# A change to a kernel

A Trainium2 kernel in raw Bass. Each change is traced through the code before it is run; then its result is given, and at the end why.

## The inputs

From the reference program:

~~~python
D_MODEL = 2048
BATCH = 1
SEQ = 256
DEPTH = 1
N_META = 16
SSM_WIDTH = D_MODEL // 2
SSM_GROUP = 16
SSM_GROUPS = SSM_WIDTH // SSM_GROUP
SSM_STATE = 64
DT_MIN = 1e-3
DT_MAX = 1e-1
HEAD_DIM = 128
N_HEADS = (D_MODEL // 2) // HEAD_DIM
N_KV_HEADS = 2
ATTN_WIDTH = N_HEADS * HEAD_DIM
KV_WIDTH = N_KV_HEADS * HEAD_DIM
WINDOW = 128
BLOCK = 128
N_BRANCH = 2
IN_COLS = SSM_WIDTH + ATTN_WIDTH + 2 * KV_WIDTH + N_BRANCH * D_MODEL
PEER_HEADS = 8
PEER_KEYS = 128
PEER_N_EXPERTS = PEER_KEYS * PEER_KEYS
PEER_QDIM = 256
PEER_TOPK = 16
PEER_TOKEN_BLOCK = 256
NORM_EPS = 1e-6
NEG_INF = -1e30
kernel_name = "hybrid_s5_swa_peer_encoder"
_drawn_inputs = setup_inputs
def setup_inputs(seed: int = 0) -> dict:
    key = jax.random.key(seed)
    ks = jax.random.split(key, 28)
    f32 = jnp.float32
    def nrm(k, shape, scale):
        return jax.random.normal(k, shape, f32) * scale
    G, P, C = SSM_GROUPS, SSM_STATE, SSM_GROUP
    n = jnp.arange(P, dtype=f32)
    return {
        "x": nrm(ks[0], (BATCH, SEQ, D_MODEL), 1.0),
        "meta_tokens": nrm(ks[1], (N_META, D_MODEL), 1.0),
        "norm_mix": 1.0 + nrm(ks[2], (DEPTH, D_MODEL), 0.05),
        "w_in": nrm(ks[3], (DEPTH, D_MODEL, IN_COLS), D_MODEL ** -0.5),
        "b_gate": nrm(ks[4], (DEPTH, N_BRANCH * D_MODEL), 0.02),
        "ssm_lam_re": -0.5 + nrm(ks[5], (DEPTH, 2, G, P), 0.01),
        "ssm_lam_im": math.pi * n + nrm(ks[6], (DEPTH, 2, G, P), 0.01),
        "ssm_log_dt": jax.random.uniform(ks[7], (DEPTH, 2, G), f32, math.log(DT_MIN), math.log(DT_MAX)),
        "ssm_b_re": nrm(ks[8], (DEPTH, 2, G, P, C), (2.0 * C) ** -0.5),
        "ssm_b_im": nrm(ks[9], (DEPTH, 2, G, P, C), (2.0 * C) ** -0.5),
        "ssm_c_re": nrm(ks[10], (DEPTH, 2, G, C, P), 0.5),
        "ssm_c_im": nrm(ks[11], (DEPTH, 2, G, C, P), 0.5),
        "ssm_d": nrm(ks[12], (DEPTH, SSM_WIDTH), 1.0),
        "ssm_w_glu": nrm(ks[13], (DEPTH, SSM_WIDTH, SSM_WIDTH), SSM_WIDTH ** -0.5),
        "ssm_b_glu": nrm(ks[14], (DEPTH, SSM_WIDTH), 0.02),
        "attn_sink": nrm(ks[15], (DEPTH, N_HEADS), 1.0),
        "w_proj_ssm": nrm(ks[16], (DEPTH, SSM_WIDTH, D_MODEL), SSM_WIDTH ** -0.5),
        "w_proj_attn": nrm(ks[17], (DEPTH, ATTN_WIDTH, D_MODEL), ATTN_WIDTH ** -0.5),
        "w_out": nrm(ks[18], (DEPTH, D_MODEL, D_MODEL), D_MODEL ** -0.5),
        "norm_ffn": 1.0 + nrm(ks[19], (DEPTH, D_MODEL), 0.05),
        "peer_w_q": nrm(ks[20], (DEPTH, D_MODEL, PEER_HEADS * PEER_QDIM), D_MODEL ** -0.5),
        "peer_k1": nrm(ks[21], (DEPTH, PEER_HEADS, PEER_KEYS, PEER_QDIM // 2), (PEER_QDIM // 2) ** -0.5),
        "peer_k2": nrm(ks[22], (DEPTH, PEER_HEADS, PEER_KEYS, PEER_QDIM // 2), (PEER_QDIM // 2) ** -0.5),
        "peer_u": nrm(ks[23], (DEPTH, PEER_N_EXPERTS, D_MODEL), D_MODEL ** -0.5),
        "peer_v": nrm(ks[24], (DEPTH, PEER_N_EXPERTS, D_MODEL), 0.5),
        "norm_final": 1.0 + nrm(ks[25], (D_MODEL,), 0.05),
    }
def setup_inputs(seed=0):
    import zlib
    import numpy as np
    out = dict(_drawn_inputs(seed))
    spreads = {}
    factors = {'b_gate': 5.237, 'ssm_lam_re': 6.799, 'ssm_b_glu': 5.101, 'attn_sink': 5.299}
    for name, (base, spread) in spreads.items():
        noise = np.random.default_rng([zlib.crc32(name.encode()), seed]).standard_normal(out[name].shape)
        drawn = base * np.exp(spread * noise) if base else spread * noise
        out[name] = __import__('jax').numpy.asarray(drawn.astype(out[name].dtype))
    for name, factor in factors.items():
        out[name] = (out[name] * factor).astype(out[name].dtype)
    return out
~~~

## The kernel

This version passes the check below. Parts that the changes do not touch are left out, as marked.

~~~python
from contextlib import ExitStack
import concourse.bass as bass
from concourse import mybir
import numpy as np
F32 = mybir.dt.float32
F32R = mybir.dt.float32r
U32 = mybir.dt.uint32
ALU = mybir.AluOpType
ACT = mybir.ActivationFunctionType
AX_X = mybir.AxisListType.X
P = 128
D = 2048
KT = D // P
META, SEQ = 16, 256
L = META + SEQ
TT = SEQ // P
SSM_W, GROUPS, GC, ST = 1024, 64, 16, 64
CT = SSM_W // P
NST = 2 * GROUPS * ST // P
SPC = NST // CT
HEADS, KVH, HD = 8, 2, 128
WINDOW = 128
GATES = 2 * D // P
PH, NK, TOPK = 8, 128, 16
EPS = 1e-6
RING = 4
# ... lines 27 to 41 left out
H2 = L // 2
KEPT = SEQ // 2 + 1
WHOLE = 4
EARLY = 2
TURN = 3
PART = (KT - WHOLE) // 2
def build(nc, W, keys, par, bw, cw, meta, x, gffn, gfin, u_tab, v_tab, out):
    top = ExitStack()
    with top:
        def sem(name):
            return top.enter_context(nc.semaphore(name))
        def sbt(stack, name, shape, dt=F32):
            return stack.enter_context(nc.sbuf_tensor(name, shape, dt))
        def over(*tensors):
            with ExitStack() as its:
                got = [sbt(its, name, shape, F32R) for name, shape in tensors]
            return got
# ... lines 59 to 65 left out
        wh1, = over(("wh1", [P, 2, D]))
        ybH, yaH = over(("ybH", [P, HEADS, SEQ]), ("yaH", [P, CT, SEQ]))
# ... lines 68 to 71 left out
        mix = ExitStack()
        mH, = over(("mH", [P, KT, SEQ]))
        hH = sbt(mix, "hH", [P, KT, L], F32R)
# ... lines 75 to 109 stand in the diff
        tb = sbt(scan, "tb", [P, 2, 2, H2])
        ang = sbt(scan, "ang", [P, 2, 2, H2])
        trig = sbt(scan, "trig", [P, 2, 2, 2, H2])
        pa = sbt(scan, "pa", [P, 2, 2, H2])
# ... lines 114 to 120 stand in the diff
        post.close()
        mix.close()
        h2f = hs2[:, :, :].rearrange("p t d -> p (t d)")
        def in_hs2(at):
# ... lines 125 to 133 stand in the diff
        squares = [a[:, :, :].rearrange("p k t -> p (k t)") for a in (ybT, yT)]
        gt = gates[:, :].rearrange("p (b k t) -> p b k t", b=2, k=KT)
        exp_ = ExitStack()
        uv = sbt(exp_, "uv", [P, UV, 2, D])
        h2T = sbt(exp_, "h2T", [P, KT, SEQ])
# ... lines 139 to 141 left out
        qp = sbt(exp_, "qp", [P, 2, SEQ])
# ... lines 143 to 157 left out
        ps = top.enter_context(nc.psum_tensor("ps", [P, 8, 512], F32))
        def col(name, a=0, b=None):
            lo, hi = COLS[name]
            return prm[:, lo + a:hi if b is None else lo + b]
        ident = col("ident")
# ... lines 163 to 191 left out
        s_uk = sem("s_uk")
        s_vp, s_ve = sem("s_vp"), sem("s_ve")
        s_qT = [sem("s_qT0"), sem("s_qT1")]
# ... lines 195 to 201 stand in the diff
        s_cp = sem("s_cp")
        s_bt, s_bs, s_at = sem("s_bt"), sem("s_bs"), sem("s_at")
        s_acur, s_am, s_abm = sem("s_acur"), sem("s_am"), sem("s_abm")
        s_kb, s_kbs, s_eye = sem("s_kb"), sem("s_kbs"), sem("s_eye")
        s_bu = sem("s_bu")
        s_tb, s_abs, s_trg = sem("s_tb"), sem("s_abs"), sem("s_trg")
        s_ang = sem("s_ang")
        s_ab = sem("s_ab")
        s_gin = sem("s_gin")
        s_gst = sem("s_gst")
        s_oc, s_os = sem("s_oc"), sem("s_os")
# ... lines 213 to 247 left out
        PPL = SPC
        PPC = SPC // 2
# ... lines 250 to 257 left out
        def units(t):
            cc, way, jp = place(t)
# ... lines 260 to 263 left out
        def whole(T):
            at = (0, 2 * D - WHOLE * P, 4 * D - 2 * WHOLE * P, 4 * D - WHOLE * P)[T % RING]
# ... lines 266 to 276 left out
        def _(sp):
            def load_weights(n0, i):
                for s in range(RING):
                    sp.wait_ge(s_wdone, n0 + s + 1 + RING * i)
# ... lines 281 to 283 left out
            sp.dma_start(xs[0:META, TT, :], meta).then_inc(s_x[TT], 16)
            for t in range(TT):
                sp.dma_start(xn[:, t, :], x[t * P:(t + 1) * P, :]).then_inc(s_x[t], 16)
            sp.dma_start(prm[:, :], par).then_inc(s_par, 16)
            with sp.Fori(0, W_Q // RING) as i:
                load_weights(0, i)
            def whole_weights(T):
                sp.wait_ge(s_wdone, RING + (W_Q + T - RING + 1 if T >= RING else W_V if T < 2 else W_Q))
                sp.dma_start(whole(T).rearrange("p k c -> p (k c)"), W[W_Q + T, :, 2 * PART * P:] if T < HEADS else
# ... lines 293 to 300 stand in the diff
                    whole_weights(T)
            for T in range(HEADS + GATES - 2, HEADS + GATES):
                whole_weights(T)
            sp.wait_ge(s_wdone, RING + W_GLU)
            load_weights(W_GLU, 0)
            for t in range(TT):
                sp.dma_start(xn[:, t, :], x[t * P:(t + 1) * P, :]).then_inc(s_x[t], 16)
            with sp.Fori(1, (W_PQ - W_GLU) // RING + 1) as i:
                load_weights(W_GLU, i)
            sp.wait_ge(s_hs, 4 + TT * 4)
            sp.dma_start(keyt[:, :, :, :].rearrange("p h s n -> p (h s n)"), keys).then_inc(s_key, 16)
            sp.dma_start(gb[:, 0, :], gffn).then_inc(s_gbd, 16)
            sp.dma_start(gb[:, 1, :], gfin).then_inc(s_gfd, 16)
            with sp.Fori(0, (W_END - W_PQ) // RING - 1) as i:
                load_weights(W_PQ + RING, i)
            for t in range(TT):
                for c in range(2):
                    sp.wait_ge(s_fin, 2 * t + c + 1)
                    cols = slice(c * D // 2, (c + 1) * D // 2)
                    sp.dma_start(out[t * P:(t + 1) * P, cols], xn[:, t, cols]).then_inc(s_out, 16)
            sp.wait_ge(s_out, 2 * 16 * TT)
        @block.gpsimd
        def _(pool):
            pool.sem_inc(s_msum, 2)
            pool.wait_ge(s_high, 1)
            pool.tensor_tensor(low_ring[:, 0, :], ring[:, 0, :], high_slot(0), ALU.subtract).then_inc(s_first, 1)
# ... lines 327 to 329 left out
            pool.tensor_tensor(hX, hH[:, KT - WHOLE:KT, META:L], hL[:, KT - WHOLE:KT, META:L], ALU.add).then_inc(s_hf, 1)
            pool.tensor_copy(hLx[:, 0:KT - WHOLE, :], hL[:, 0:KT - WHOLE, META:L]).then_inc(s_hf, 1)
# ... lines 332 to 342 left out
            def rest_half(h):
                pool.wait_ge(s_gn, h + 1)
                pool.dma_start(gate_lo(h % 4), half_weights(h), accum_op=ALU.add).then_inc(s_ga[h % 4], 16)
# ... lines 346 to 357 left out
            for T in range(TT):
                with pool.Fori(0, PH // 2) as g:
                    for hh in range(2):
                        hd = T * PH + 2 * g + hh
                        pool.wait_ge(s_eid, hd + 1)
                        for j in range(TOPK):
                            m = hd * TOPK + j
                            s = j % UV
                            at = bass.IndirectOffsetOnAxis(ap=eid[:, hh, j:j + 1], axis=0)
                            pool.wait_ge(s_dot, m + 1)
                            pool.sem_inc(s_lone, 1)
                            pool.indirect_dma_start(uv[:, s, 0, :], None, u_tab, at).then_inc(s_u[s], 16)
                            pool.wait_ge(s_ex, m + 1)
                            pool.sem_inc(s_lone, 1)
                            pool.indirect_dma_start(uv[:, s, 1, :], None, v_tab, at).then_inc(s_vv[s], 16)
        @block.scalar
        def _(act):
            act.sem_inc(s_hT, 4)
            act.sem_inc(s_uk, 2)
# ... lines 377 to 383 left out
            def high(n, i=0, back=2):
# ... lines 385 to 387 left out
                nc.scalar.activation(high_slot(n), ring[:, n % RING, :], ACT.Copy).then_inc(s_high, 1)
# ... lines 389 to 391 left out
            nc.scalar.activation(squares[0][0:META, :], xs[0:META, TT, :], ACT.Square, accum_out=st[0:META, 1:2]).then_inc(s_sq, 1)
# ... lines 393 to 402 left out
            nc.scalar.activation(xs[0:META, TT, :], xs[0:META, TT, :], ACT.Copy, scale=st[0:META, 10:11]).then_inc(s_xsm, 1)
            high(0, back=None)
            for k in range(KT):
                act.wait_ge(s_tr, k + 1)
                nc.scalar.activation(hH[:, k, :], ps[:, k % 4, 0:L], ACT.Copy, scale=col("gmix", k, k + 1)).then_inc(s_hT, 1)
            high(1)
            def query_minus_high(h, half):
                use, q = divmod(2 * h + half, 4)
                act.wait_ge(s_gc[q], 16 * use + 16)
                nc.scalar.activation(gate_lo(q), gate_hi(q), ACT.Copy, scale=-1.0).then_inc(s_gn, 1)
# ... lines 413 to 419 stand in the diff
                    nc.scalar.activation(disc[:, 7, :], disc[:, 4, :], ACT.Sin, scale=TWO_PI / 2).then_inc(s_trig0, 1)
            for half in range(3):
                query_minus_high(0, half)
            for t in range(TT):
                act.wait_ge(s_vp, t + 1)
                nc.scalar.activation(vr[:, t, :], ps[:, 2 + t, 0:KVH * HD], ACT.Copy).then_inc(s_ve, 1)
            act.wait_ge(s_wdone, RING + W_Q)
            nc.scalar.activation(vm[:, :], ps[0:META, 4, 0:KVH * HD], ACT.Copy).then_inc(s_ve, 1)
            query_minus_high(0, 3)
            def queries(h):
# ... lines 430 to 432 left out
                nc.scalar.activation(qT[:, h % 2, :], ps[:, h % 2, 0:SEQ], ACT.Copy, scale=HD ** -0.5
                                     ).then_inc(s_qT[h % 2], 1)
                if h + 2 < HEADS + EARLY:
                    query_minus_high(h + 2, 0)
            def input_rows(b, cc):
# ... lines 438 to 453 stand in the diff
                    a = 2 * h + qb
                    act.wait_ge(s_nm, a + 1)
# ... lines 456 to 459 left out
                if h == TURN:
# ... lines 461 to 468 left out
            def turns(b, t):
# ... lines 470 to 474 left out
                at = units(t).start
# ... lines 476 to 481 left out
            def minus_high(b, t, half):
                use, q = gate_half(b, t, half)
                act.wait_ge(s_gc[q], 16 * use + 16)
                nc.scalar.activation(gate_lo(q), gate_hi(q), ACT.Copy, scale=-1.0).then_inc(s_gn, 1)
            def take_y(b, cc):
                ct = 2 * b + cc
                act.wait_ge(s_y, PPC * ct + PPC + PPL)
                for j in range(4):
                    for q in range(2):
                        at = 64 * (j % 2) + 32 * q
# ... lines 492 to 549 left out
            part = GATES * SEQ // CT
# ... lines 551 to 647 left out
        def _(dve):
# ... lines 649 to 660 left out
            def step(ins):
                n_v[0] += 1
                ins.then_inc(s_v, 1)
                dve.wait_ge(s_v, n_v[0])
# ... lines 665 to 671 left out
            def discretise():
# ... lines 673 to 718 left out
                yield step(nc.vector.tensor_scalar(d[20], d[12], 1.0, None, ALU.add))
                yield step(nc.vector.tensor_tensor(d[21], d[16], d[20], ALU.mult))
                yield step(nc.vector.tensor_tensor(d[22], d[18], d[13], ALU.mult))
                yield step(nc.vector.tensor_tensor(d[21], d[21], d[22], ALU.subtract))
                yield step(nc.vector.tensor_tensor(d[22], d[16], d[13], ALU.mult))
                yield step(nc.vector.tensor_tensor(d[23], d[18], d[20], ALU.mult))
                yield step(nc.vector.tensor_tensor(d[22], d[22], d[23], ALU.add))
# ... lines 726 to 733 stand in the diff
                step(nc.vector.tensor_tensor(ss, dst, dst, ALU.mult))
                step(nc.vector.tensor_tensor(ss, ss, v, ALU.mult))
                step(nc.vector.tensor_scalar(ss, ss, -0.5, 1.5, ALU.mult, ALU.add))
                step(nc.vector.tensor_tensor(dst, dst, ss, ALU.mult))
            def factors(a, b, g):
                dve.wait_ge(s_sq, 2 + g)
                nc.vector.tensor_scalar(st[:, 3 + a:3 + b], st[:, a:b], 1.0 / D, EPS, ALU.mult, ALU.add).then_inc(s_ms, 1)
# ... lines 741 to 750 left out
            for k in range(KT):
                dve.wait_ge(s_hT, 4 + k + 1)
                nc.vector.scalar_tensor_tensor(hL[:, k, :], ps[:, k % 4, 0:L], col("gmix", k, k + 1), hH[:, k, :],
                                               ALU.mult, ALU.subtract).then_inc(s_hL, 1)
# ... lines 755 to 762 left out
            def softmax_front(h, qb):
                a = 2 * h + qb
                dve.wait_ge(s_sc, a + 1)
                nc.vector.scalar_tensor_tensor(lg[:, qb, 0:L], alibi[:, qb, :], float(2.0 ** (-8.0 * (h + 1) / HEADS)),
                                               ps[:, 6 + qb, 0:L], ALU.mult, ALU.add).then_inc(s_lg, 1)
                nc.vector.tensor_copy(lg[:, qb, L:L + 1], col("sink", h, h + 1)).then_inc(s_lg, 1)
                dve.wait_ge(s_lg, 2 * a + 2)
                nc.vector.tensor_reduce(sm[:, qb, 0:1], lg[:, qb, :], AX_X, ALU.max, negate=True).then_inc(s_nm, 1)
            def softmax_back(h, qb):
# ... lines 772 to 775 left out
                nc.vector.tensor_scalar(pr[:, qb, 0:L], pr[:, qb, 0:L], sm[:, qb, 2:3], None, ALU.mult).then_inc(s_pn, 1)
            def weights_T(h, qb):
                a = 2 * h + qb
                dve.wait_ge(s_pt, a + 1)
                nc.vector.tensor_copy(pT[0:META, qb, 0:P], ps[0:META, 2 + qb, 0:P]).then_inc(s_pT, 1)
# ... lines 781 to 785 left out
            def scalars(b, cc):
                ct = 2 * b + cc
                dve.wait_ge(s_ye, ct + 1)
                nc.vector.tensor_copy(scur[:, cc].rearrange("p k i -> p (k i)"),
                                      scal[:, bass.ds(ct, 1), 0:NSCUR, :].rearrange("p a k i -> p (a k i)")).then_inc(s_scur, 1)
                nc.vector.tensor_copy(ucur[:, cc, :], flat(ukT[:, bass.ds(ct, 1), :])).then_inc(s_scur, 1)
                dve.wait_ge(s_scur, 2 * ct + 2)
            def four(ap):
                return ap.rearrange("p (j w o) -> p w j o", w=2, o=1).broadcast_to([P, 2, 4, 32])
# ... lines 795 to 823 stand in the diff
                kr, ki, kn = ((2, 3, 4), (6, 7, 8))[q]
                def co(k):
# ... lines 826 to 831 stand in the diff
                    dve.wait_ge(s_cp, 8 * ct + 4)
                for k, (c, of) in enumerate(((cre, kr), (cim, ki), (cre, kn), (cim, kr))):
                    nc.vector.tensor_tensor(cs[:, k], c, co(of), ALU.mult).then_inc(s_cpl, 1)
            def out_matrices(b, cc, q):
                ct = 2 * b + cc
                dve.wait_ge(s_cpl, 16 + 8 * ct + 4 * q + 4)
                if q == 0:
                    dve.wait_ge(s_y, PPC * ct + PPC)
                for r in range(2):
                    for way in range(2):
                        at = 32 * (q if way else 1 - q)
                        nc.vector.tensor_tensor(cp[:, cc, r, way::2, at:at + 32], cs[:, 2 * r, way::2, :], cs[:, 2 * r + 1, way::2, :],
                                                ALU.subtract).then_inc(s_cp, 1)
            dve.wait_ge(s_uk, 2 + W_V)
            dve.wait_ge(s_wdone, RING + W_Q)
            for j in range(4):
                nc.vector.tensor_copy(eye32[32 * j:32 * j + 32, :], ident[32 * j:32 * j + 32, 32 * j:32 * j + 32]).then_inc(s_eye, 1)
# ... lines 849 to 851 left out
            for h in range(HEADS):
# ... lines 853 to 865 left out
                elif h == TURN + 1:
                    stepped_inputs(0, 0)
                elif h == TURN + 2:
                    out_products(0, 0, 0)
                    out_matrices(0, 0, 0)
                elif h == TURN + 3:
                    out_products(0, 0, 1)
                    out_matrices(0, 0, 1)
            values(HEADS - 1, 1)
            def direct_terms(b, cc):
# ... lines 876 to 884 stand in the diff
                dve.wait_ge(s_tb, n + 1)
                nc.vector.scalar_tensor_tensor(ang[:, s, :, :], ang[:, s, :, :], MAGIC, tb[:, s, :, :],
                                               ALU.subtract, ALU.subtract).then_inc(s_ang, 1)
            def input_products(b, t):
                s, n = t % 2, PPL * b + t
                dve.wait_ge(s_trg, 2 * n + 6)
                dve.wait_ge(s_bu, n + 1 + PPL)
                dve.wait_ge(s_os, n + 2)
                bu = ps[:, 2:4, 0:2 * H2].rearrange("p u (r t) -> p u r t", r=2)
                def turn(k):
                    return trig[:, s, k, :, :].rearrange("p u (o t) -> p u o t", o=1).broadcast_to([P, 2, 2, H2])
                nc.vector.tensor_tensor(pa[:, :, :, :], bu, turn(0), ALU.mult).then_inc(s_ab, 1)
                nc.vector.tensor_tensor(pb[:, :, :, :], bu[:, :, ::-1, :], turn(1), ALU.mult).then_inc(s_ab, 1)
            def turned_inputs(b, t):
                n = PPL * b + t
                dve.wait_ge(s_ab, 2 * n + 4)
                nc.vector.tensor_tensor(pa[:, :, 0, :], pa[:, :, 0, :], pb[:, :, 0, :], ALU.add).then_inc(s_gin, 1)
                nc.vector.tensor_tensor(pa[:, :, 1, :], pa[:, :, 1, :], pb[:, :, 1, :], ALU.subtract).then_inc(s_gin, 1)
            def scans(b, t):
                n, cc = PPL * b + t, t // PPC
                at = units(t).start
# ... lines 906 to 911 left out
            def turned_back(b, t):
                s, n = t % 2, PPL * b + t
                kept, to = (slice(0, KEPT - 1), slice(1, KEPT)) if t % 2 else (slice(H2 - KEPT, H2), slice(0, KEPT))
                dve.wait_ge(s_gst, 4 * n + 4)
                dve.wait_ge(s_y, n - 1 + PPL)
                def turn(k):
                    return trig[:, s, k, :, kept].rearrange("p u (o t) -> p u o t", o=1).broadcast_to([P, 2, 2, kept.stop - kept.start])
                nc.vector.tensor_tensor(oc[:, s, :, :, to], turn(0), pa[:, :, :, kept], ALU.mult).then_inc(s_oc, 1)
                nc.vector.tensor_tensor(os_[:, s, :, :, to], turn(1), pa[:, :, :, kept], ALU.mult).then_inc(s_os, 1)
            def real_parts(b, t):
                s, n = t % 2, PPL * b + t
                dve.wait_ge(s_oc, n + 3)
                dve.wait_ge(s_os, n + 3)
                nc.vector.tensor_tensor(oc[:, s, :, 0, :], oc[:, s, :, 0, :], os_[:, s, :, 1, :], ALU.subtract
                                        ).then_inc(s_re, 1)
# ... lines 927 to 932 stand in the diff
                    turned_inputs(*behind(b, t, 2))
                    scans(*behind(b, t, 2))
            def scan_body(b, first=False, last=False):
                for t in range(PPL):
                    cc = t // PPC
                    ready = first and t < PPC
                    if t % PPC == 0:
# ... lines 940 to 948 left out
                    if t % PPC == 0:
# ... lines 950 to 952 left out
                    elif t % PPC == 1:
                        if not ready:
                            out_matrices(b, cc, 0)
                            out_products(b, cc, 1)
                    elif t % PPC == 2:
                        if not ready:
# ... lines 959 to 966 stand in the diff
            scan_body(BODIES - 1, last=True)
            for t in range(2):
# ... lines 969 to 972 left out
            nc.vector.tensor_tensor(ybL[:, :, :], ybT[:, :, :], ybH[:, :, :], ALU.subtract).then_inc(s_ybl, 1)
            dve.wait_ge(s_gel, 1)
            for m in range(CT):
                dve.wait_ge(s_sig, m + 1)
                nc.vector.tensor_tensor(fresh[:, m % 4, :], yT[:, m, :], qT[:, m % 2, :], ALU.mult).then_inc(s_gv, 1)
# ... lines 978 to 980 left out
                nc.vector.tensor_tensor(yaL[:, m, :], fresh[:, m % 4, :], yaH[:, m, :], ALU.subtract).then_inc(s_ya, 1)
                if m in (5, 6):
                    low(W_PROJ + m - 5)
            dve.wait_ge(s_sgg, CT)
# ... lines 985 to 993 left out
            for n in range(W_OUT, W_PQ):
                c, g = (n - W_OUT) // 4, (n - W_OUT) % 4
                if g == 3:
                    dve.wait_ge(s_wdone, RING + n + 1)
                    for T in range(TT):
                        if c == 0:
                            dve.wait_ge(s_x[T], 32)
                        nc.vector.tensor_tensor(hs2[:, T, 512 * c:512 * (c + 1)], ps[:, 2 * ((c + 1) % 2) + T, :],
                                                xn[:, T, 512 * c:512 * (c + 1)], ALU.add).then_inc(s_hs, 1)
# ... lines 1003 to 1009 left out
            nc.vector.tensor_scalar(st[:, 7:9], st[:, 0:2], 1.0 / D, EPS, ALU.mult, ALU.add).then_inc(s_ms2, 1)
# ... lines 1011 to 1021 left out
            def select(hd, hh):
# ... lines 1023 to 1034 left out
                def rows(ap):
# ... lines 1036 to 1102 left out
        def _(pe):
# ... lines 1104 to 1177 left out
            def values(h, qb):
# ... lines 1179 to 1186 left out
                nc.tensor.matmul(o, vm[:, kv], pT[0:META, qb, 0:P], start=False, stop=True).then_inc(s_av, 1)
            def half_tile(t, half, of, q, use):
# ... lines 1189 to 1195 left out
                for m in range(PART):
# ... lines 1197 to 1199 left out
                    ins = nc.tensor.matmul(dst, wl[:, m, :], hH[:, k, META:L], start=False, stop=(k == 2 * PART - 1))
# ... lines 1201 to 1205 left out
            def half_gate(b, t, half):
                use, q = gate_half(b, t, half)
                if half == 0:
                    pe.wait_ge(s_gs, SPC * b + t + 1)
# ... lines 1210 to 1233 stand in the diff
            queries(0, 0)
            queries(0, 1)
            for h in range(HEADS):
# ... lines 1237 to 1244 stand in the diff
                    input_turns(0, 0)
                queries(h + 1, 0)
                if h == TURN + 2:
                    pe.wait_ge(s_yb, 2 * h)
                    stepped_turns(0, 0)
                transposes(h, 0)
# ... lines 1251 to 1269 stand in the diff
            pe.wait_ge(s_yb, 2 * HEADS)
            pe.wait_ge(s_pT, 4 * HEADS)
            def state_inputs(b, t):
# ... lines 1273 to 1293 stand in the diff
                cc, way, jp = place(t)
                pe.wait_ge(s_re, n + 1)
                if t % PPC == 0:
                    pe.wait_ge(s_cp, 8 * (2 * b + cc) + 8)
                    pe.wait_ge(s_ye, 2 * b + cc + 1)
                if t % PPC == 1:
                    pe.wait_ge(s_kbs, 2 + 2 * b + cc + 1)
                for k, got in enumerate((oc[:, s, :, 0, :], oc[:, s, :, 1, :], os_[:, s, :, 0, :])):
                    for u in range(2):
                        j = 2 * jp + u
                        rhs = got[:, u, KEPT - 1::-1] if way else got[:, u, :]
                        ins = nc.tensor.matmul(ps[64 * u:64 * u + 64, 6 + cc, KEPT * jp:KEPT * (jp + 1)],
                                               cp[:, cc, min(k, 1), 2 * j + way, :], rhs,
                                               start=(way == 0 and k == 0), stop=(way == 1 and k == 2))
# ... lines 1308 to 1317 stand in the diff
                    cc = t // PPC
                    if first:
                        for g, half in FIRST_HALVES[t][0:1]:
                            half_gate(b, g, half)
                    else:
                        half_gate(*behind(b, t, LAG), 0)
                    if t >= 1 or not first:
                        state_inputs(*behind(b, t, 1))
# ... lines 1326 to 1332 stand in the diff
                        state_outputs(*behind(b, t, 3))
                    if first:
                        for g, half in FIRST_HALVES[t][1:]:
# ... lines 1336 to 1338 left out
            scan_body(0, first=True)
            with pe.Fori(1, BODIES - 1) as b:
                scan_body(b)
            scan_body(BODIES - 1, last=True)
# ... lines 1343 to 1351 left out
            pe.wait_ge(s_ab, 2 + NST)
# ... lines 1353 to 1359 left out
            pe.wait_ge(s_ya, CT)
            pe.wait_ge(s_ybl, 1)
            pe.wait_ge(s_gs, 2 + GATES)
            with pe.Fori(0, KT // 4) as i:
                for q in range(4):
# ... lines 1365 to 1368 left out
                    split_product(ps[:, q % 2, SEQ:2 * SEQ], W_PROJ + q, lambda k: ybH[:, k, :], lambda k: ybL[:, k, :],
                                  ks=range(HEADS), block0=CT, last=HEADS - 1).then_inc(s_wdone, 1)
# ... lines 1371 to 1377 left out
            for c in range(4):
                pe.wait_ge(s_hs, 2 * c + 2)
                for g in range(4):
# ... lines 1381 to 1385 left out
                    for k in range(4 * g, 4 * g + 4):
                        for T in range(TT):
                            dst, rows = ps[:, 2 * ((c + 1) % 2) + T, :], slice(T * P, (T + 1) * P)
# ... lines 1389 to 1468 left out
def lay_out(a):
# ... lines 1470 to 1474 left out
    def rows(w, c):
# ... lines 1476 to 1499 left out
        np.broadcast_to(np.arange(L, dtype=np.float32), (P, L)), np.eye(P, dtype=np.float32), alibi,
        np.broadcast_to(np.arange(TOPK, dtype=np.float32), (P, TOPK)), column(f("norm_ffn")[0], KT)], axis=1)
    bw = np.zeros((CT, SPC // 2, 2, GC, 2, 2, 2, ST), np.float32)
# ... lines 1503 to 1526 left out
~~~

## The check

Each version is built for the chip and then run in the instruction-level simulator with its race detector on. The run must end, and the outputs must be finite and agree with the reference within bounds. A version can fail by a data race, a semaphore race, a deadlock, NaN or inf, wrong values, a read of memory that it has not written, or a refusal by the build. The simulator fills memory that was never written with NaN and refuses most reads of bytes that still belong to an earlier tile. The race detector takes semaphore waits and drains, with what follows from them, as order. Queue order serves between TensorE's matmuls and transposes, except in the row-tile case below; on another engine it does not order a compute instruction's write after an earlier compute instruction's read, whatever the distance. It also counts as data races, when nothing orders them, two engines on one PSUM bank and 32-partition quadrant, reads included; two matmuls from different row tiles of one tiling mode into one bank and quadrant; and two Pool instructions in which different Q7 cores both read or both write the same 16 partitions, the cores being counted from each operand's start partition. A wait on an engine's compute instruction covers its earlier compute instructions. Most reads of SBUF or PSUM bytes last written under another tensor's name are refused, padding included.

## Change 1, to the kernel above

~~~diff
--- before.py
+++ after.py
@@ -75,35 +75,35 @@
         yaL, = over(("yaL", [P, CT, SEQ]))
         ukT = sbt(mix, "ukT", [P, 10, L])
         vm = sbt(mix, "vm", [META, KVH * HD])
+        with ExitStack() as its:
+            kinds1 = sbt(its, "kinds1", [P, 1024])
         vr = sbt(mix, "vr", [P, TT, KVH * HD])
+        qT = sbt(mix, "qT", [P, 2, SEQ])
         ybL, = over(("ybL", [P, HEADS, SEQ]))
         ybT = sbt(mix, "ybT", [P, HEADS, SEQ])
         yT = sbt(mix, "yT", [P, CT, SEQ])
         wh3, = over(("wh3", [P, 2, D]))
         gates = sbt(mix, "gates", [P, GATES * SEQ])
-        qT = sbt(mix, "qT", [P, 2, SEQ])
         uP = sbt(mix, "uP", [P, 2, 2, L], F32R)
         sm = sbt(mix, "sm", [P, 2, 4])
         scal = sbt(mix, "scal", [P, CT, NSC, SPC])
         scur = sbt(mix, "scur", [P, 2, NSCUR, SPC])
         acur = sbt(mix, "acur", [P, 2, SPC])
-        bs0 = sbt(mix, "bs0", [P, 2, 2, P])
         eye32 = sbt(mix, "eye32", [P, 32])
         ucur = sbt(mix, "ucur", [P, 2, L])
-        bwL, = over(("bwL", [P, 2, 2, 2, P]))
-        bwt = sbt(mix, "bwt", [P, 2, 2, 2, P])
+        bwt = sbt(mix, "bwt", [P, 2, 2, P])
         cwt = sbt(mix, "cwt", [P, 2, SPC, 2, 32])
         pre = ExitStack()
         hL = sbt(pre, "hL", [P, KT, L], F32R)
         pre.close()
         att = ExitStack()
-        sbt(att, "before_pr", [P, 2048 + 1024 + 2048 + 1024 + 128 + 2 * 544])
+        sbt(att, "before_pr", [P, 2048 + 2048 + 2048 + 1024 + 128 + 2 * 544])
         pr = sbt(att, "pr", [P, 2, L + 1])
         pT = sbt(att, "pT", [P, 2, 3 * P])
         att.close()
         scan = ExitStack()
-        bwH = sbt(scan, "bwH", [P, 2, 2, 2, 2, P], F32R)
-        abL = sbt(scan, "abL", [P, 2, 2, 2, P], F32R)
+        inH = sbt(scan, "inH", [P, 2, 8, P], F32R)
+        inL = sbt(scan, "inL", [P, 2, 8, P], F32R)
         cp = sbt(scan, "cp", [P, 2, 2, SPC, 64])
         cs = sbt(scan, "cs", [P, 4, SPC, 32])
         kb = sbt(scan, "kb", [P, 2, 2, 32])
@@ -114,7 +114,7 @@
         pb = sbt(scan, "pb", [P, 2, 2, H2])
         scan.close()
         post = ExitStack()
-        gated = bwt[:, :, :, :, :].rearrange("p c d r s -> p c d (r s)")
+        gated = cwt[:, :, :, :, :].rearrange("p c (d i) r k -> p c d (i r k)", d=2)
         fresh = sbt(post, "fresh", [P, 4, SEQ])
         mL = sbt(post, "mL", [P, KT, SEQ], F32R)
         wh2 = sbt(post, "wh2", [P, 2, D], F32R)
@@ -125,9 +125,12 @@
             n = 8 * KEPT
             return h2f[:, at * n:(at + 1) * n].rearrange("p (s u r t) -> p s u r t", s=2, u=2, r=2)
         oc, os_ = in_hs2(0), in_hs2(1)
-        bs = [bs0, vr[:, :, :].rearrange("p a (r s) -> p a r s", r=2)]
-        am = h2f[:, 2064:3088].rearrange("p (k w j c) -> p k w j c", k=4, w=2, j=4)
-        ab = h2f[:, 3088:3600].rearrange("p (w r s) -> p w r s", w=2, r=2)
+        am = cs[:, :, :, :].rearrange("p (w k) (r j) c -> p w k r j c", w=2, r=2)
+        kinds = [a.rearrange("p (w r j k c) -> p w r j k c", w=2, r=2, j=4, k=2) for a in (h2f[:, 2064:3088], kinds1[:, :])]
+        def turned_b(cc, way):
+            return kinds[cc][:, way, :, :, 1 - way, :]
+        def both_kinds(cc, way, r, jp):
+            return kinds[cc][:, way, r, 2 * jp:2 * jp + 2, :, :].rearrange("p u k c -> p (u k c)")
         lg = yT[:, :, :].rearrange("p k t -> p (k t)")[:, 0:2 * (L + 1)].rearrange("p (s t) -> p s t", s=2)
         disc = gates[:, 3 * D:3 * D + 24 * NST].rearrange("p (k n) -> p k n", k=24)
         xs = gates[:, 0:3 * D].rearrange("p (t d) -> p t d", t=3)
@@ -195,7 +198,7 @@
         s_sc, s_lg, s_nm, s_pe, s_pn, s_pt, s_pT, s_av, s_yb = (
             sem(n) for n in ("s_sc", "s_lg", "s_nm", "s_pe", "s_pn", "s_pt", "s_pT", "s_av", "s_yb"))
         s_al = sem("s_al")
-        s_bw = [sem("s_bw0"), sem("s_bw1")]
+        s_bw = sem("s_bw")
         s_cw = [sem("s_cw0"), sem("s_cw1")]
         s_scur, s_cpl = sem("s_scur"), sem("s_cpl")
         s_inH, s_inL = sem("s_inH"), sem("s_inL")
@@ -293,8 +296,9 @@
                              W[W_GATE + T - HEADS, :, 2 * PART * P:]).then_inc(s_gp[T % RING], 16)
             for ct in range(CT):
                 cc = ct % 2
-                sp.wait_ge(s_bu, PPC * ct + PPC)
-                sp.dma_start(bwt[:, cc, :, :, :].rearrange("p d r s -> p (d r s)"), bw[ct, :, :]).then_inc(s_bw[cc], 16)
+                if ct:
+                    sp.wait_ge(s_bt, ct)
+                sp.dma_start(bwt[:, :, :, :].rearrange("p d r s -> p (d r s)"), bw[ct, :, :]).then_inc(s_bw, 16)
                 sp.wait_ge(s_cpl, 8 * ct + 8)
                 sp.dma_start(cwt[:, cc, :, :, :].rearrange("p i r c -> p (i r c)"), cw[ct, :, :]).then_inc(s_cw[cc], 16)
                 for T in range(HEADS + PPC * ct - 2 if ct else 0, HEADS + PPC * ct + 2):
@@ -413,7 +417,14 @@
             for m in range(W_V):
                 act.wait_ge(s_wdone, RING + m + 1)
                 high(m + 2)
-                nc.scalar.activation(ukT[:, m, :], ps[:, m % 2, 0:L], ACT.Copy).then_inc(s_uk, 1)
+                if m < CT:
+                    for j in range(4):
+                        for q in range(2):
+                            at = 64 * (j % 2) + 32 * q
+                            ins = nc.scalar.activation(ukT[at:at + 32, m, H2 * (j // 2):H2 * (j // 2 + 1)], ps[32 * j:32 * j + 32, m % 2, q:L:2], ACT.Copy)
+                else:
+                    ins = nc.scalar.activation(ukT[:, m, :], ps[:, m % 2, 0:L], ACT.Copy)
+                ins.then_inc(s_uk, 1)
                 if m == SINES:
                     act.wait_ge(s_f0, 1)
                     nc.scalar.activation(disc[:, 6, :], disc[:, 4, :], ACT.Sin, scale=TWO_PI).then_inc(s_trig0, 1)
@@ -438,16 +449,15 @@
                 ct = 2 * b + cc
                 act.wait_ge(s_bt, ct + 1)
                 act.wait_ge(s_kb, ct + 1)
-                nc.scalar.activation(bs[cc].rearrange("p d r s -> p (d r s)"), ps[:, 4, :], ACT.Copy).then_inc(s_bs, 1)
+                for way in range(2):
+                    ins = nc.scalar.activation(turned_b(cc, way), ps[:, 4, 256 * way:256 * (way + 1)].rearrange("p (r j c) -> p r j c", r=2, j=4), ACT.Copy)
+                ins.then_inc(s_bs, 1)
             def inputs_high(b, cc):
                 ct = 2 * b + cc
-                act.wait_ge(s_bw[cc], 16 * b + 16)
                 act.wait_ge(s_bu, PPC * ct + PPC)
-                nc.scalar.activation(bwH[:, cc, 1, :, :, :].rearrange("p d r s -> p (d r s)"),
-                                     bwt[:, cc, :, :, :].rearrange("p d r s -> p (d r s)"), ACT.Copy).then_inc(s_inH, 1)
                 nc.scalar.activation(uP[:, cc, 0, :], ucur[:, cc, :], ACT.Copy).then_inc(s_inH, 1)
                 act.wait_ge(s_at, ct + 1)
-                nc.scalar.activation(bwH[:, cc, 0, :, :, :].rearrange("p d r s -> p (d r s)"), ps[:, 5, :], ACT.Copy).then_inc(s_inH, 1)
+                nc.scalar.activation(inH[:, cc, :, :], ps[:, 4:6, :].rearrange("p b (k s) -> p (b k) s", s=P), ACT.Copy).then_inc(s_inH, 1)
             queries(0)
             for h in range(HEADS):
                 for qb in range(TT):
@@ -726,8 +736,11 @@
                 yield step(nc.vector.tensor_scalar(d[23], d[22], -1.0, None, ALU.mult))
                 for k, a in ((0, 8), (1, 9), (2, 16), (3, 18), (4, 19), (6, 21), (7, 22), (8, 23), (9, 20), (10, 13)):
                     nc.vector.tensor_copy(scal[:, :, k, :], d[a].rearrange("p (c i) -> p c i", i=SPC))
-                for i in range(SPC):
-                    ins = nc.vector.tensor_copy(scal[:, :, 5, i], col("dskip"))
+                yield step(nc.vector.memset(scal[:, :, 5, :], 0.0))
+                for j in range(4):
+                    for q in range(2):
+                        at = 64 * (j % 2) + 32 * q
+                        ins = nc.vector.tensor_copy(scal[at:at + 32, :, 5, j // 2], col("dskip")[32 * j:32 * j + 32, :])
                 yield step(ins)
             def rstd(dst, ss, v, root):
                 step(nc.vector.reciprocal(dst, root))
@@ -795,29 +808,27 @@
             def stepped_inputs(b, cc):
                 ct = 2 * b + cc
                 if not (isinstance(ct, int) and ct == 0):
-                    dve.wait_ge(s_am, 4 * ct)
-                    dve.wait_ge(s_abm, 2 * ct)
+                    dve.wait_ge(s_cp, 8 * ct)
+                    dve.wait_ge(s_abm, 4 * ct)
                     dve.wait_ge(s_at, ct)
                 nc.vector.tensor_copy(acur[:, :, :].rearrange("p k i -> p (k i)"),
                                       scal[:, bass.ds(ct, 1), NSCUR:NSC, :].rearrange("p a k i -> p (a k i)")).then_inc(s_acur, 1)
                 dve.wait_ge(s_acur, ct + 1)
                 dve.wait_ge(s_bs, ct + 1)
-                for k, (r, c) in enumerate(((0, 0), (1, 1), (1, 0), (0, 1))):
-                    nc.vector.tensor_tensor(am[:, k], bs[cc][:, :, r, :].rearrange("p w (j c) -> p w j c", j=4),
-                                            four(acur[:, c, :]), ALU.mult).then_inc(s_am, 1)
+                for way in range(2):
+                    for k, c in enumerate((0, 1)):
+                        a = acur[:, c, way::2].rearrange("p (o j i) -> p o j i", o=1, i=1).broadcast_to([P, 2, 4, 32])
+                        nc.vector.tensor_tensor(am[:, way, k], turned_b(cc, way), a, ALU.mult).then_inc(s_am, 1)
                 dve.wait_ge(s_am, 4 * ct + 4)
-                for r, op in enumerate((ALU.subtract, ALU.add)):
-                    nc.vector.tensor_tensor(ab[:, :, r, :].rearrange("p w (j c) -> p w j c", j=4), am[:, 2 * r], am[:, 2 * r + 1], op
-                                            ).then_inc(s_abm, 1)
+                for way in range(2):
+                    for r, op in enumerate((ALU.subtract, ALU.add)):
+                        nc.vector.tensor_tensor(kinds[cc][:, way, r, :, way, :], am[:, way, 0, r], am[:, way, 1, 1 - r], op).then_inc(s_abm, 1)
             def inputs_low(b, cc):
                 ct = 2 * b + cc
-                dve.wait_ge(s_inH, 3 * ct + 3)
+                dve.wait_ge(s_inH, 2 * ct + 2)
                 nc.vector.tensor_tensor(uP[:, cc, 1, :], ucur[:, cc, :], uP[:, cc, 0, :], ALU.subtract).then_inc(s_inL, 1)
-                nc.vector.tensor_tensor(abL[:, cc, :, :, :].rearrange("p d r s -> p (d r s)"), ps[:, 5, :],
-                                        bwH[:, cc, 0, :, :, :].rearrange("p d r s -> p (d r s)"), ALU.subtract).then_inc(s_inL, 1)
-                nc.vector.tensor_tensor(bwL[:, cc, :, :, :].rearrange("p d r s -> p (d r s)"),
-                                        bwt[:, cc, :, :, :].rearrange("p d r s -> p (d r s)"),
-                                        bwH[:, cc, 1, :, :, :].rearrange("p d r s -> p (d r s)"), ALU.subtract).then_inc(s_inL, 1)
+                nc.vector.tensor_tensor(inL[:, cc, :, :], ps[:, 4:6, :].rearrange("p b (k s) -> p (b k) s", s=P), inH[:, cc, :, :],
+                                        ALU.subtract).then_inc(s_inL, 1)
             def out_products(b, cc, q):
                 ct = 2 * b + cc
                 cre, cim = cwt[:, cc, :, 0, :], cwt[:, cc, :, 1, :]
@@ -826,6 +837,7 @@
                     return scur[:, cc, k, :].rearrange("p (i o) -> p i o", o=1).broadcast_to([P, SPC, 32])
                 if q == 0:
                     dve.wait_ge(s_cw[cc], 16 * b + 16)
+                    dve.wait_ge(s_abm, 4 * ct + 4)
                     if not (isinstance(ct, int) and ct == 0):
                         dve.wait_ge(s_cp, 8 * ct)
                 else:
@@ -876,9 +888,10 @@
                 ct = 2 * b + cc
                 dve.wait_ge(s_kb, 2 + ct + 1)
                 dve.wait_ge(s_ye, ct + 1)
-                nc.vector.scalar_tensor_tensor(kb[:, cc, :, :], eye32[:, :].rearrange("p (o c) -> p o c", o=1).broadcast_to([P, 2, 32]),
-                                               scur[:, cc, 5, 0:1], ps[:, 4, 0:64].rearrange("p (w c) -> p w c", w=2), ALU.mult, ALU.add
-                                               ).then_inc(s_kbs, 1)
+                for jp in range(2):
+                    ins = nc.vector.scalar_tensor_tensor(kb[:, cc, jp, :], eye32[:, :], scur[:, cc, 5, jp:jp + 1],
+                                                         ps[:, 2, 2 * H2 + 32 * jp:2 * H2 + 32 * (jp + 1)], ALU.mult, ALU.add)
+                ins.then_inc(s_kbs, 1)
             def angles(b, t):
                 s, n = t % 2, PPL * b + t
                 dve.wait_ge(s_ang, n + 2)
@@ -927,6 +940,8 @@
             def pair(b, t, first=False):
                 if t >= 2 or not first:
                     input_products(*behind(b, t, 2))
+                if t % PPC == 0 and (t or not first):
+                    direct_terms(*((b, 0) if t else (b - 1, 1)))
                 if t >= 3 or not first:
                     real_parts(*behind(b, t, 3))
                 if t >= 2 or not first:
@@ -959,8 +974,6 @@
                             out_matrices(b, cc, 1)
                         if not (last and cc):
                             stepped_inputs(*after(b, t))
-                    else:
-                        direct_terms(b, cc)
             scan_body(0, first=True)
             with dve.Fori(1, BODIES - 1) as b:
                 scan_body(b)
@@ -1210,24 +1223,22 @@
                 half_tile(t, half, HEADS // RING + SPC // RING * b + t // RING, q, use)
             def input_turns(b, cc):
                 ct = 2 * b + cc
-                pe.wait_ge(s_bw[cc], 16 * b + 16)
-                pe.wait_ge(s_kbs, ct + 1)
+                pe.wait_ge(s_bw, 16 * ct + 16)
                 if not (isinstance(ct, int) and ct == 0):
-                    pe.wait_ge(s_bs, ct)
+                    pe.wait_ge(s_inL, 2 * ct)
                 for way in range(2):
                     for r in range(2):
                         at = (2 * way + r) * P
-                        ins = nc.tensor.transpose(ps[:, 4, at:at + P], bwt[:, cc, way, r, :], ident)
+                        ins = nc.tensor.transpose(ps[:, 4, at:at + P], bwt[:, way, r, :], ident)
                 ins.then_inc(s_bt, 1)
             def stepped_turns(b, cc):
                 ct = 2 * b + cc
-                pe.wait_ge(s_abm, 2 * ct + 2)
-                if not (isinstance(ct, int) and ct == 0):
-                    pe.wait_ge(s_inL, 3 * ct)
+                pe.wait_ge(s_abm, 4 * ct + 4)
                 for way in range(2):
                     for r in range(2):
-                        at = (2 * way + r) * P
-                        ins = nc.tensor.transpose(ps[:, 5, at:at + P], ab[:, way, r, :], ident)
+                        for jp in range(2):
+                            at = (2 * r + jp) * P
+                            ins = nc.tensor.transpose(ps[:, 4 + way, at:at + P], both_kinds(cc, way, r, jp), ident)
                 ins.then_inc(s_at, 1)
             pe.wait_ge(s_hf, 2)
             pe.wait_ge(s_uk, 2 + W_V)
@@ -1237,8 +1248,6 @@
                 scores(h, 0)
                 scores(h, 1)
                 if h:
-                    if h == TURN + 3:
-                        pe.wait_ge(s_inL, 3)
                     values(h - 1, 1)
                 if h == TURN:
                     pe.wait_ge(s_yb, 2 * h - 1)
@@ -1251,19 +1260,22 @@
                 queries(h + 1, 1)
                 if h == TURN:
                     pe.wait_ge(s_bs, 1)
+                elif h == TURN + 2:
+                    pe.wait_ge(s_inL, 2)
                 values(h, 0)
                 transposes(h, 1)
             queries(HEADS + 1, 0)
             values(HEADS - 1, 1)
-            def direct_terms(b, cc, last=False):
+            def direct_terms(b, cc):
                 ct = 2 * b + cc
                 pe.wait_ge(s_cp, 8 * ct + 8)
-                pe.wait_ge(s_bs, ct + (1 if last else 2))
+                pe.wait_ge(s_bs, ct + 1)
                 for way in range(2):
-                    for r in range(2):
-                        for j in range(4):
+                    for j in range(4):
+                        for r in range(2):
                             at = 0 if way else 32
-                            ins = nc.tensor.matmul(ps[32 * j:32 * j + 32, 4, 32 * way:32 * way + 32], bs[cc][:, way, r, 32 * j:32 * j + 32],
+                            to, jp = 64 * (j % 2) + 32 * way, 2 * H2 + 32 * (j // 2)
+                            ins = nc.tensor.matmul(ps[to:to + 32, 2, jp:jp + 32], turned_b(cc, way)[:, r, j, :],
                                                    cp[:, cc, r, 2 * j + way, at:at + 32], start=(r == 0), stop=(r == 1))
                 ins.then_inc(s_kb, 1)
             queries(HEADS + 1, 1)
@@ -1273,21 +1285,18 @@
                 n = PPL * b + t
                 cc, way, jp = place(t)
                 if t % PPC == 0:
-                    pe.wait_ge(s_inL, 3 * (2 * b + cc) + 3)
+                    pe.wait_ge(s_inL, 2 * (2 * b + cc) + 2)
+                if t % PPC == 3:
+                    pe.wait_ge(s_kbs, 2 + 2 * b + cc + 1)
                 pe.wait_ge(s_ab, 2 * n + 2)
                 for r in range(2):
-                    for odd in range(2):
-                        for part in range(3):
-                            for u in range(2):
-                                rows = slice(32 * (2 * jp + u), 32 * (2 * jp + u) + 32)
-                                if part < 2:
-                                    w = bwH[rows, cc, odd, way, r, :]
-                                else:
-                                    w = (bwL if odd else abL)[rows, cc, way, r, :]
-                                x = uP[rows, cc, part % 2, :]
-                                x = x[:, L - 1 - odd::-2] if way else x[:, odd::2]
-                                ins = nc.tensor.matmul(ps[:, 2 + u, r * H2:(r + 1) * H2], w, x, start=(odd == 0 and part == 0),
-                                                       stop=(odd == 1 and part == 2))
+                    for part in range(3):
+                        for u in range(2):
+                            rows = slice(64 * u, 64 * u + 64)
+                            w = (inH if part < 2 else inL)[rows, cc, 4 * way + 2 * r + jp, :]
+                            x = uP[rows, cc, part % 2, H2 * jp:H2 * (jp + 1)]
+                            ins = nc.tensor.matmul(ps[:, 2 + u, r * H2:(r + 1) * H2], w, x[:, ::-1] if way else x,
+                                                   start=(part == 0), stop=(part == 2))
                 ins.then_inc(s_bu, 1)
             def state_outputs(b, t):
                 s, n = t % 2, PPL * b + t
@@ -1308,10 +1317,9 @@
                     if way and k == 0:
                         for q in range(2):
                             for u in range(2):
-                                rows = slice(32 * (2 * jp + u), 32 * (2 * jp + u) + 32)
                                 at = 64 * u + 32 * q
-                                nc.tensor.matmul(ps[at:at + 32, 6 + cc, KEPT * jp + q:KEPT * jp + q + SEQ // 2], kb[rows, cc, q, :],
-                                                 ucur[rows, cc, META + q::2], start=False, stop=False)
+                                nc.tensor.matmul(ps[at:at + 32, 6 + cc, KEPT * jp + q:KEPT * jp + q + SEQ // 2], kb[at:at + 32, cc, jp, :],
+                                                 ucur[at:at + 32, cc, H2 * jp + META // 2:H2 * (jp + 1)], start=False, stop=False)
                 ins.then_inc(s_y, 1)
             def scan_body(b, first=False, last=False):
                 for t in range(PPL):
@@ -1326,7 +1334,7 @@
                     if t % PPC == 1 and not (last and cc):
                         input_turns(*after(b, t))
                     if t % PPC == 3:
-                        direct_terms(b, cc, last and cc == 1)
+                        direct_terms(b, cc)
                         if not (last and cc):
                             stepped_turns(*after(b, t))
                     if t >= 3 or not first:
~~~

### Trace

1. The diff, in order.
   - SBUF: `kinds1` is overlaid by `vr` and `qT`. `bs0` and `bwL` go and `bwt` halves. `inH`/`inL` replace `bwH`/`abL`, and `before_pr` grows.
   - Views: `gated` moves to `cwt`, `am` to `cs`, and `kinds` covers h2f[2064:3088] and `kinds1`.
   - SP: one `s_bw`, with a wait on `s_bt`.
   - ACT: `ukT` is split by parity, `input_rows` writes `turned_b`, and `inputs_high` reads banks 4 and 5.
   - DVE: `dskip` is re-laid, and `stepped_inputs`, `inputs_low` and `out_products` change. `direct_terms` reads bank 2 and moves into `pair`.
   - PE: the turns use banks 4 and 5, the prologue wait moves, `direct_terms` writes bank 2, and `state_inputs` and `kb` operands change.

2. Sizes. SPC = 64/8 = 8, PPL = 8, PPC = 4, H2 = 136. `kinds1` has 1024 words; `vr` 512 plus `qT` 512 cover it exactly. `scan` up to `trig` is 2048+2048+2048+1024+128+544+544, which `before_pr` now matches. Mix loses 1024 words where scan gains 1024, so no growth needs a sum.

3. Is `kinds1` ever read under another name? ACT writes k = 1-way and DVE writes k = way, so the two ways fill all 1024 words before `stepped_turns`. The first write is `input_rows(0,1)`, behind `s_bt` 2, which PE raises after the last `values` and `scores`. A wait on a PE instruction covers those earlier reads. Closed.

4. Can `am` on `cs` collide with the output products? `stepped_inputs(ct)` waits `s_cp` 8*ct; each `out_matrices` adds 4, so both of ct-1 have read `cs`. `out_products` q=0 waits `s_abm` 4*ct+4, the four combines of ct. Both directions are ordered.

5. `kinds[cc]` reuse. `s_kb` carries a credit of 2 (DVE waits `2 + ct + 1`). `input_rows(ct)` waits ct+1, so `direct_terms(ct-2)` is done. DVE's half waits `s_at` ct, past `stepped_turns(ct-2)`. This holds.

6. `bwt` single buffer: the load for ct waits `s_bt` ct, after the transposes of ct-1 and hence after PE's wait for all 16*ct. Two DMAs never share `s_bw` in flight. For ct=2 the load waits on `input_turns(0,1)` at t=1 and is needed at t=5. There is no cycle here.

7. Values. Row 64*(j%2)+32*q and column H2*(j//2) hold channel block j at parity q. Stepped weights sit at k = way: the forward scan pairs stepped with even tokens, the backward scan (first token L-1) with odd ones. That equals the old `L - 1 - odd::-2`. Index 4*way+2*r+jp of `inH` is bank 4+way, column (2*r+jp)*128. `kb` rows 64*u+32*q meet the same rows of `ucur`, and `dskip` is laid out alike. The algebra closes.

8. Row tiles. `state_inputs` now uses 64-row tiles, rows 64*u, into bank 2+u: one row tile per bank. The `kb` matmul pairs row tile `at` with output quadrant `at`, so no two 32-row tiles share a quadrant.

9. Prologue. `stepped_turns(0,0)` writes banks 4 and 5 after `s_yb` 10. PE then waits `s_inL` 2 before `values(5, 0)`, where the old wait stood before `values(5, 1)`. Does DVE run `inputs_low(0,0)` before it needs `values(5,0)`? DVE's loop lines are left out, so this stays undecided.

10. `direct_terms` in bank 2. Columns 272 to 335 lie beside the 0 to 271 of `state_inputs`. With r innermost each group closes before the next `start` in that quadrant, so the written bits cause no loss. The Trainium skill's PSUM page treats a PE write and a VectorE access to one bank and quadrant as colliding even at disjoint columns, so order against DVE's reads of `ps[:, 2:4, 0:2 * H2]` is needed.

11. One direction: PE's later `state_inputs` against DVE's `direct_terms` read. `if t % PPC == 3: pe.wait_ge(s_kbs, ...)` guards state_inputs(3), which PE issues at t=4. Closed.

12. The other direction: PE at t=3 issues state_inputs(2), then `direct_terms(0)`. state_inputs(2) waited only for input_products(1) (`s_ab` 2n+2 with credit 2). DVE's input_products(2), in pair 4, waits `s_bu` 11, raised before `direct_terms` starts. What puts that read after the bank 2 write? `stepped_turns(0,1)` follows on PE and raises `s_at` 2; ACT's `inputs_high` waits for it and DVE's `inputs_low` waits `s_inH`. If `inputs_low` stands before `pair`, in left-out lines, this path covers the middle trips.

13. Last trip, n=31 (b=3, t=7, ct=7). PE issues state_inputs(30), raising `s_bu` to 39, then `direct_terms(3,1)` behind `s_cp` 64 and `s_bs` 8. `if not (last and cc)` drops `stepped_turns`, so there is no `s_at` or `s_inH` step. DVE's input_products(30) is in the tail and waits `s_trg` 66, `s_bu` 39 and `s_os` 32.
   - `s_bu` 39 precedes the bank 2 write.
   - `s_os` is DVE's own.
   - `turned_back(29)` waits `s_y` 36, which is state_outputs(27), at PE t=30.
   - ACT's `take_y` for ct=6 waits `s_y` 36 too.
   Nor does PE wait for input_products(30): `s_ab` 62 covers 29 only.

14. Did the old code have this gap? It wrote bank 4 there, and DVE ran `direct_terms` in the `else` at t=7, waiting on `s_kb` before the tail products. The new `pair` calls `input_products` first and waits `s_kb` afterwards, so that fence is gone exactly where the bank became shared. The order on ACT behind `s_trg` is unseen.

15. Weighing: the printed lines leave PE's `direct_terms(3,1)` write and DVE's input_products(30) read unordered in bank 2, all quadrants. The prologue wait of step 9 is a possible deadlock with unseen lines. Layout, algebra and buffer reuse close. The forecast is a PSUM bank race at the end of the scan.

Verdict before the run: it fails with a data race (chance of passing: 42 in 100).

### Result

The version failed with a data race.

~~~text
PsumBankConflict: PSUM bank conflict (core 0): DVE READ(ps) and the earlier PE WRITE(ps) both use PSUM bank 2, partitions 0-31, and nothing orders them: the earlier instruction is PE instruction #1322 and engine DVE is only synchronized with PE instructions through #1316.
Prior Instruction I-8706 :  PE Matmult out=[dt.float32@ps_set+1328:[[4096, 32], [1, 32]]] in=[dt.float32@cp_set+800:[[2048, 128], [1, 32]], dt.float32@hs2_set+2480:[[4096, 128], [1, 32]]] start_tensor_calc=False stop_tensor_calc=True tile_size=(128, 32) tile_position=(0, 0) 
Current Instruction I-4084 : DVE TensorTensor wait:S[s_os]>=4 out=[dt.float32@pa_set:[[544, 128], [1, 544]]] in=[dt.float32@ps_set+1024:[[4096, 128], [512, 2], [1, 272]], dt.float32@trig_set:[[1088, 128], [136, 2], [0, 2], [1, 136]]] op=AluOpType.mult  update:S[s_ab]++1
~~~

## Trying a fix

Step 12 names the pair: input_products(0, 2), whose n + 2 is the message's `s_os` 4, and direct_terms(0, 0), whose j = 2, r = 1 matmul is #1322; #1316 ends state_inputs(0, 2). Step 14's order in `pair` is the cause, so the `s_kb` wait must come first.

~~~diff
--- before.py
+++ after.py
@@ -939,8 +939,8 @@
                                         ).then_inc(s_re, 1)
             def pair(b, t, first=False):
+                if t % PPC == 0 and (t or not first):
+                    direct_terms(*((b, 0) if t else (b - 1, 1)))
                 if t >= 2 or not first:
                     input_products(*behind(b, t, 2))
-                if t % PPC == 0 and (t or not first):
-                    direct_terms(*((b, 0) if t else (b - 1, 1)))
                 if t >= 3 or not first:
                     real_parts(*behind(b, t, 3))
~~~

DVE now waits for `s_kb` before input_products at t = 4 and t = 0, so PE's direct_terms write lies behind both reads of bank 2, the tail included if it calls `pair`, as is likely. PE's direct_terms needs out_matrices and input_rows, both earlier, so no cycle appears. state_inputs still waits for `s_kbs` and `s_ab`. The remaining risk is a later fault, in left-out lines or the tail, that this race hid. Chance of passing: 84 in 100.

The patched version failed with a data race.

~~~text
RaceCondition: Single-core race (core 0)
WRITE(wh3) without proper synchronization with prior op WRITE(h2T) which is Activation instruction #620, but this WRITE is only synchronized with Activation instructions through #618.
Prior Instruction I-2861 : ACT Activation wait:S[s_t2]>=1 out=[dt.float32@h2T_set:[[4096, 128], [1, 256]]] in=[dt.float32@ps_set+2048:[[4096, 128], [1, 256]], 0, dt.float32@prm_set+1224:[[1240, 128], [1, 1]], 0] func=ActivationFunctionType.Copy  update:S[s_h2T]++1
Current Instruction I-2870 : ACT Activation wait:S[s_wdone]>=80 out=[dt.float32r@wh3_set+2048:[[4096, 128], [1, 2048]]] in=[dt.float32@ring_set+6144:[[8192, 128], [1, 2048]], 0, 1, 0] func=ActivationFunctionType.Copy  update:S[s_high]++1
~~~

### A second try, on top of the first

The first fault is gone: the scan completes and a second one, hidden by it, shows. ACT's #620 writes `h2T`'s first 256 words; ACT's next write, into `wh3` + 2048 under `s_wdone` 80, knows ACT only through #618, and its queue orders nothing. The change's `qT` line before `ybL` set this off. From `hH`, `wh3` starts at 4352 + 2720 + 256 + 512 + 512 + 2048 + 2048 = 12448 and ends at 16544; before it ended at 16032. With `UV` likely 4 and `exp_` likely starting where `mix` does, `h2T` starts at 16384, so 160 words overlap. `wh3` must end by there. Moving `kinds1`, `vr` and `qT` together behind `gates` ends it at 15520, returns `qT` to its old place and keeps `kinds1` under dead bytes; no wait is needed.

~~~diff
--- before.py
+++ after.py
@@ -76,8 +76,4 @@
         ukT = sbt(mix, "ukT", [P, 10, L])
         vm = sbt(mix, "vm", [META, KVH * HD])
-        with ExitStack() as its:
-            kinds1 = sbt(its, "kinds1", [P, 1024])
-        vr = sbt(mix, "vr", [P, TT, KVH * HD])
-        qT = sbt(mix, "qT", [P, 2, SEQ])
         ybL, = over(("ybL", [P, HEADS, SEQ]))
         ybT = sbt(mix, "ybT", [P, HEADS, SEQ])
@@ -85,4 +81,8 @@
         wh3, = over(("wh3", [P, 2, D]))
         gates = sbt(mix, "gates", [P, GATES * SEQ])
+        with ExitStack() as its:
+            kinds1 = sbt(its, "kinds1", [P, 1024])
+        vr = sbt(mix, "vr", [P, TT, KVH * HD])
+        qT = sbt(mix, "qT", [P, 2, SEQ])
         uP = sbt(mix, "uP", [P, 2, 2, L], F32R)
         sm = sbt(mix, "sm", [P, 2, 4])
~~~

`wh3` now spans 11424 to 15520, clear of `h2T` at the likely 16384, and `gates` still follows `yT`. `mix` keeps its total, so `uP`, `scan` and `post` do not move. `kinds1` still lies exactly under `vr` and `qT`, whose readers in `values` and `scores` are ordered before it; `h2T` comes after PE's last read of it. The risks are left-out overlays that count on the place of `ybT` or `yT`, and values, which no run has compared yet. Chance of passing: 83 in 100.

The patched version passed the check.

The passing run confirms both orders: DVE's `s_kb` wait before `input_products`, and `wh3` clear of `h2T`; the patched version was not run on a chip. It cures both, giving up the overlap of PE's direct terms with DVE's products, and the place of `kinds1`, `vr` and `qT` before `ybL`. In the first try, "lies behind both reads of bank 2" has the direction wrong: with the `s_kb` wait first, PE's write comes before both reads. "ACT's next write" is unsupported: the message shows only a later one. `UV`, the start of `exp_` and the tail's `pair` stay guesses.

## Why change 1 failed

Two rules decide the case. The first comes from the message and the Trainium skill's PSUM page: two engines on one bank and quadrant collide even at disjoint columns. Before the change the direct terms had bank 4, away from the input sums. By that page an actual overlap on trn2 raises `PSUM_COLLISION` and can corrupt the read, so the chip is exposed too. No chip run was made.

The second comes from the check, as the second message shows: queue order on ACT does not order two writes to the same bytes. When a tensor below an overlay moves, the overlay's span therefore has to be recounted, and any new overlap needs an order, with no bytes overwritten that are still to be read. What kept `wh3` and `h2T` apart before the change was address alone: `qT` stood behind `gates`, so `wh3` began 512 words lower. The patch takes both `vr` and `qT` out from under it, so it begins 512 words below even that.

The trace in hindsight. Steps 10, 12 and 14 hold and decided the first fault: the shared bank, the missing order after `s_bu`, and the lost fence.

Step 12's cover, "this path covers the middle trips", was conditional on `inputs_low` standing before `pair` in left-out lines. The message shows the very trip traced there without that order.

Step 15 is false in place: "a PSUM bank race at the end of the scan". The report came in the first body, and the n=30 case of step 13 was not reached in that run. Its "Layout, algebra and buffer reuse close" is false for the layout, by the overlap of `wh3` and `h2T`.

Step 2's totals recount correctly, but "so no growth needs a sum" passed over the places inside `mix`: `wh3` had moved up by 512 words, which the second run showed.

Step 9's open deadlock doubt is settled for the simulator, since the patched version keeps `pe.wait_ge(s_inL, 2)` before `values(h, 0)` and its run ended.

To carry over. When a matmul result moves into a PSUM bank that another engine already uses, check that each of that engine's accesses to the same quadrants is ordered before or after the new write, by a wait or by what follows from one, disjoint columns notwithstanding. When a buffer changes its place, recount the start and end of what is laid after it, not only the total.
